# A change to a kernel

A Trainium2 kernel in Tile. Each change is traced through the code before it is run; then its result is given, and at the end why.

## The inputs

From the reference program:

~~~python
D_MODEL = 2048
BATCH = 1
SEQ = 512
DEPTH = 1
CHUNK = 64
QBLOCK = 128
FOX_HEADS = 16
FOX_HEAD_DIM = 64
FOX_WIDTH = FOX_HEADS * FOX_HEAD_DIM
MLA_HEADS = 8
MLA_NOPE_DIM = 128
MLA_ROPE_DIM = 64
MLA_V_DIM = 128
MLA_Q_LORA = 512
MLA_KV_LORA = 256
MLA_QK_DIM = MLA_NOPE_DIM + MLA_ROPE_DIM
MLA_WIDTH = MLA_HEADS * MLA_V_DIM
ROPE_THETA = 10000.0
D_FF = 4 * D_MODEL
LN_EPS = 1e-5
RMS_EPS = 1e-6
N_ADA = 6
IN_SPLITS = (3 * FOX_WIDTH, FOX_HEADS, MLA_Q_LORA, MLA_KV_LORA, MLA_ROPE_DIM, D_MODEL, D_MODEL)
D_IN = sum(IN_SPLITS)
kernel_name = 'hybrid_fox_mla_sqrelu_block'
_drawn_inputs = setup_inputs
def setup_inputs(seed: int = 0) -> dict:
    key = jax.random.key(seed)
    ks = jax.random.split(key, 24)
    beta = (8.0 * DEPTH) ** -0.25
    f32 = jnp.float32
    def nrm(k, shape, fan_in, mult=1.0):
        return jax.random.normal(k, shape, f32) * (fan_in ** -0.5) * mult
    def gain(k, shape):
        return 1.0 + 0.02 * jax.random.normal(k, shape, f32)
    def bias(k, shape):
        return 0.02 * jax.random.normal(k, shape, f32)
    return {
        'x': jax.random.normal(ks[0], (BATCH, SEQ, D_MODEL), f32),
        'c': jax.random.normal(ks[1], (BATCH, D_MODEL), f32),
        'w_ada': nrm(ks[2], (DEPTH, D_MODEL, N_ADA * D_MODEL), D_MODEL),
        'b_ada': bias(ks[3], (DEPTH, N_ADA * D_MODEL)),
        'w_in': nrm(ks[4], (DEPTH, D_MODEL, D_IN), D_MODEL),
        'b_forget': jax.random.uniform(ks[5], (DEPTH, FOX_HEADS), f32, minval=1.0, maxval=5.0),
        'g_q_norm': gain(ks[6], (DEPTH, MLA_Q_LORA)),
        'w_q_up': nrm(ks[7], (DEPTH, MLA_Q_LORA, MLA_HEADS * MLA_QK_DIM), MLA_Q_LORA),
        'g_kv_norm': gain(ks[8], (DEPTH, MLA_KV_LORA)),
        'w_kv_up': nrm(ks[9], (DEPTH, MLA_KV_LORA, MLA_HEADS * (MLA_NOPE_DIM + MLA_V_DIM)), MLA_KV_LORA),
        'w_branch_fox': nrm(ks[10], (DEPTH, FOX_WIDTH, D_MODEL), FOX_WIDTH),
        'w_branch_mla': nrm(ks[11], (DEPTH, MLA_WIDTH, D_MODEL), MLA_WIDTH),
        'w_out': nrm(ks[12], (DEPTH, D_MODEL, D_MODEL), D_MODEL, beta),
        'ln1_g': gain(ks[13], (DEPTH, D_MODEL)),
        'ln1_b': bias(ks[14], (DEPTH, D_MODEL)),
        'w_mlp_up': nrm(ks[15], (DEPTH, D_MODEL, D_FF), D_MODEL),
        'w_mlp_down': nrm(ks[16], (DEPTH, D_FF, D_MODEL), D_FF, beta),
        'ln2_g': gain(ks[17], (DEPTH, D_MODEL)),
        'ln2_b': bias(ks[18], (DEPTH, D_MODEL)),
    }
def setup_inputs(seed=0):
    import zlib
    import numpy as np
    out = dict(_drawn_inputs(seed))
    spreads = {}
    factors = {'g_q_norm': 8.0,
     'w_q_up': 3.512,
     'g_kv_norm': 8.0,
     'ln1_g': 2.758,
     'ln1_b': 2.81,
     'ln2_g': 2.83,
     'ln2_b': 2.843}
    for name, (base, spread) in spreads.items():
        noise = np.random.default_rng([zlib.crc32(name.encode()), seed]).standard_normal(out[name].shape)
        drawn = base * np.exp(spread * noise) if base else spread * noise
        out[name] = __import__('jax').numpy.asarray(drawn.astype(out[name].dtype))
    for name, factor in factors.items():
        out[name] = (out[name] * factor).astype(out[name].dtype)
    return out
~~~

## The kernel

This version passes the check below. Parts that the changes do not touch are left out, as marked.

~~~python
import math
from contextlib import ExitStack
import numpy as np
import concourse.bass as bass
import concourse.tile as tile
from concourse import mybir
from concourse._compat import with_exitstack
F32 = mybir.dt.float32
F32R = mybir.dt.float32r
BF16 = mybir.dt.bfloat16
AF = mybir.ActivationFunctionType
ALU = mybir.AluOpType
AX = mybir.AxisListType
P = 128
S = 512
D = 2048
KT = D // P
NT = S // P
FH = 16
FW = 1024
QL = 512
KVL = 256
RD = 64
MH = 8
DFF = 4 * D
LN_EPS = 1e-5
RMS_EPS = 1e-6
ALPHA = 2.0**0.25
MLA_SCALE = 192.0**-0.5
RB = 3
HB = 4
BIG = 1.0e37
HUGE = 3.0e38
NFB = DFF // 512
OFF_V = 2048
OFF_CQ = 3088
OFF_GA = 3920
OFF_GB = 5968
CONST_F32 = 4 * P + S + S
CONST_BF = 4 * P
def host_constants():
# ... lines 42 to 55 left out
    ).astype(np.float32)
    ang = (pos[:, None] * inv_freq[None, :]).astype(np.float32)
    cos = np.cos(ang).astype(np.float32).T
    sin = np.sin(ang).astype(np.float32).T
# ... lines 60 to 62 left out
    b[:, 0:P] = np.eye(P)
    b[:, P : 2 * P] = np.where(idx[None, :] <= idx[:, None], 0.0, BIG)
    b[:, 2 * P : 3 * P] = np.where(idx[None, :] // 64 <= idx[:, None] // 64, 0.0, BIG)
    b = b[:, : 3 * P]
    return c, b.astype(mybir.dt.np(BF16))
def f(t):
    return t.bitcast(F32)
@with_exitstack
def tile_block(
# ... lines 72 to 81 left out
    g_kv_norm,
    w_kv_up,
    w_branch_fox,
    w_branch_mla,
# ... lines 86 to 95 left out
):
    nc = tc.nc
    PSUM = bass.MemoryType.PSUM
    def pool(name, bufs=1, side="left", space=None):
        st = ExitStack()
        kw = {} if space is None else {"space": space}
        if space is None:
            kw["side"] = side
        p = st.enter_context(tc.tile_pool(name=name, bufs=bufs, reuse_waits="tile", **kw))
        return p, st
    def dram(shape, name):
        return tc.dram_tile(list(shape), F32, name=name)
    gate_d = [dram([P, S], f"gate_d{i}") for i in range(2 * KT)]
    ada_d = [dram([1, 512], f"ada_d{i}") for i in range(8)]
# ... lines 110 to 115 left out
    cc = cp.tile([P, 4 * P], F32, name="cc")
    nc.sync.dma_start(cc, const_f[:, 0 : 4 * P])
    ident = cc[:, 0:P]
    tri = cc[:, P : 2 * P]
    ones = cc[:, 2 * P : 3 * P]
    rotm = cc[:, 3 * P : 4 * P]
    cb = cp.tile([P, 3 * P], BF16, name="cb")
    nc.gpsimd.dma_start(cb, const_b)
    identb = cb[:, 0:P]
    mask_fox = cb[:, P : 2 * P]
    mask_mla = cb[:, 2 * P : 3 * P]
    cols = cp.tile([P, P], F32, name="cols")
    cols2 = cp.tile([P, 8], F32, name="cols2")
    g1c, b1c = cols[:, 96:112], cols[:, 112:128]
    csil = cp.tile([P, KT], F32, name="csil")
    sh2 = cp.tile([P, KT], F32, name="sh2")
    sc2 = cp.tile([P, KT], F32, name="sc2")
    ga2 = cp.tile([P, KT], F32, name="ga2")
    ba2 = cp.tile([P, KT], F32, name="ba2")
    bfb = cp.tile([P, FH], F32, name="bfb")
    b_row = b_ada[0:1, :]
    def bank(name, tag="m", bufs=2, pl=None):
        return (pl or ps).tile([P, 512], F32, name=name, tag=tag, bufs=bufs)
    def gbanks(name, pl=None):
        return [bank(f"{name}_{j}", "g", 6, pl) for j in range(4)]
    def wload(src, nk, ncol, heads=None, out=None):
        raw = wp.tile([P, 1024], F32, name="raw", tag="raw", bufs=RB)
        rv = raw[:, : nk * ncol].rearrange("p (k c) -> p k c", k=nk)
        nc.sync.dma_start(rv, src.rearrange("(k p) c -> p k c", p=P))
        whs, wls = [], []
        for k in range(nk):
            if out is None:
                hi = wp.tile([P, 512], F32R, name="whi", tag="whi", bufs=HB)[:, :ncol]
                lo = wp.tile([P, 512], F32R, name="wlo", tag="wlo", bufs=HB)[:, :ncol]
            else:
                hi, lo = out[k]
            if heads is None:
                parts = [(rv[:, k], hi, lo)]
            else:
                nh, a, b = heads
                s4 = rv[:, k].rearrange("p (h c) -> p h c", h=nh)
                parts = []
                for o0, c0, cw in ((0, 0, a), (nh * a, a, b)):
                    d = [t[:, o0 : o0 + nh * cw].rearrange("p (h c) -> p h c", h=nh) for t in (hi, lo)]
                    parts.append((s4[:, :, c0 : c0 + cw], d[0], d[1]))
            for r_, h_, l_ in parts:
                nc.scalar.copy(h_, r_)
                nc.vector.tensor_sub(l_, r_, f(h_))
            whs.append(hi)
            wls.append(lo)
        return whs, wls
    def mm3(o, ah, al, bh, bl, start, stop):
        nc.tensor.matmul(o, ah, bh, start=start, stop=False)
        nc.tensor.matmul(o, ah, bl, start=False, stop=False)
        nc.tensor.matmul(o, al, bh, start=False, stop=stop)
    def group_fm(w, c0, ncol, acts, kts, name, done, pl=None, cols_=slice(0, S)):
        hold = {}
        def step(i):
            if i == 0:
                hold["b"] = gbanks(name, pl)
            ks = kts[i : i + 2]
            nk = len(ks)
            wh, wl = wload(w[ks[0] * P : (ks[-1] + 1) * P, c0 : c0 + ncol], nk, ncol)
            fin = i + nk == len(kts)
            todo = [(j, kk) for j in range(4) for kk in range(nk)]
            if i + nk < len(kts):
                todo.sort(key=lambda z: z[1])
            for j, kk in todo:
                ah, al = acts[ks[kk]]
                cs = slice(j * P, (j + 1) * P)
                mm3(
                    hold["b"][j][:, cols_], wh[kk][:, cs], wl[kk][:, cs], ah[:, cols_], al[:, cols_],
                    i + kk == 0, fin and kk == nk - 1,
                )
            if fin:
                done(hold["b"])
        return [lambda i=i: step(i) for i in range(0, len(kts), 2)]
    def group_tm(w, c0, ncol, acts, kts, name, done, pl=None, toks=range(NT), spread=1):
        hold = {}
        n = len(kts)
        def step(i):
# ... lines 197 to 199 left out
            ks = kts[i : i + 2]
            nk = len(ks)
            hold["w"].append((i, *wload(w[ks[0] * P : (ks[-1] + 1) * P, c0 : c0 + ncol], nk, ncol)))
            if i // 2 >= n // 2 - spread and i + 2 < n:
                return
            todo = [(b_, ic, kk) for b_ in range(len(toks)) for ic in range(len(hold["w"])) for kk in range(nk)]
            if i + 2 < n:
                todo.sort(key=lambda z: z[1:])
            for b_, ic, kk in todo:
                i0, wh, wl = hold["w"][ic]
                ah, al = acts[kts[i0 + kk] - kts[0]]
                cs = slice(toks[b_] * P, (toks[b_] + 1) * P)
                mm3(
                    hold["b"][b_][:, :ncol], ah[:, cs], al[:, cs], wh[kk], wl[kk],
                    i0 + kk == 0, i0 + kk == n - 1,
                )
            hold["w"] = []
            if i + nk == n:
                done(hold["b"])
        return [lambda i=i: step(i) for i in range(0, n, 2)]
    def merge(*lists, lo=0.0, hi=1.0):
        order = []
        for n, l in enumerate(lists):
            b0, b1 = (lo, hi) if n else (0.0, 1.0)
            order += [(b0 + (i + 0.5) / len(l) * (b1 - b0), n, i) for i in range(len(l))]
        order.sort()
        for _, n, i in order:
            lists[n][i]()
    def rstd(pl, v, n, tag):
        y = pl.tile([P, n], F32, name=f"rs_y_{tag}")
        t = pl.tile([P, n], F32, name=f"rs_t_{tag}")
        nc.scalar.activation(y, v, AF.Sqrt)
        nc.vector.reciprocal(y, y)
        nc.vector.tensor_mul(t, y, y)
        nc.vector.scalar_tensor_tensor(t, t, -0.5, v, ALU.mult, ALU.mult)
        nc.vector.scalar_tensor_tensor(y, t, 1.5, y, ALU.add, ALU.mult)
        return y
    qk_p, st_qk = pool("qk")
    qT = [qk_p.tile([P, S], F32, name=f"qT{i}") for i in range(8)]
    kT = [qk_p.tile([P, S], F32, name=f"kT{i}") for i in range(8)]
    vp, st_v = pool("v")
    v = vp.tile([P, NT, FW], F32, name="v")
    zf = vp.tile([P, NT, FH], F32, name="zf")
    up_, st_u = pool("u", side="right")
    u = [
        (up_.tile([P, S], F32R, name=f"uh{k}"), up_.tile([P, S], F32R, name=f"ul{k}"))
# ... lines 246 to 249 left out
    craw = sp.tile([P, KT], F32, name="craw")
    nc.sync.dma_start(craw, c.rearrange("b (p k) -> (b p) k", p=P))
    rows = sp.tile([P, P], F32, name="rows")
# ... lines 253 to 255 left out
    rows2 = sp.tile([8, P], F32, name="rows2")
# ... lines 257 to 264 left out
    def gemv_steps(cols_at, w, holds, pms=None):
        def step(k0, nk):
            apl = ada_pool["p"]
            rvs = []
            for c0, hold in zip(cols_at, holds):
                if k0 == 0:
                    hold.append(apl.tile([P, 512], F32, name="acc", tag="acc", bufs=3))
                raw = apl.tile([P, 1024], F32, name="araw", tag="araw", bufs=4 if apl is ap_ else 3)
# ... lines 273 to 289 left out
        nk = 1024 // w
        return [lambda k0=k0: step(k0, nk) for k0 in range(0, KT, nk)]
    def gemv_cols(acc, w, n):
        pm = bank(n)
        for j in range(w // P):
            nc.tensor.matmul(
                pm[:, j : j + 1], acc[:, j * P : (j + 1) * P], ones[:, 0:1], start=True, stop=True
            )
        return pm
# ... lines 299 to 301 left out
    def x_step(ka, nk):
        xs = sp.tile([P, NT, 2 * P], F32, name="xs", tag="xs", bufs=2)[:, :, : nk * P]
        nc.sync.dma_start(xs, xv[:, :, ka * P : (ka + nk) * P])
        for kk in range(nk):
            px = bank(f"px{ka + kk}")
            for t in range(NT):
                nc.tensor.transpose(px[:, t * P : (t + 1) * P], xs[:, t, kk * P : (kk + 1) * P], ident)
            xT[ka + kk] = sp.tile([P, S], F32, name=f"xT{ka + kk}", tag="xT", bufs=8)
            nc.scalar.copy(xT[ka + kk], px)
    def mod_steps(bi):
        ka, kb = blocks[bi]
        w = (kb - ka) * P
        nk = kb - ka
# ... lines 315 to 320 left out
        def finish():
            scb = sp.tile([P, 4], F32, name="scb", tag="scb", bufs=2)
            shb = sp.tile([P, 4], F32, name="shb", tag="shb", bufs=2)
            if pms:
                for pm, acc, ofs, dst in ((pms[0], hs[0], KT, scb), (pms[1], hh[0], 0, shb)):
                    for j in range(nk):
                        nc.tensor.matmul(
                            pm[j][:, 0:1], acc[:, j * P : (j + 1) * P], ones[:, 0:1], start=False, stop=True
                        )
                        bc = cols[:, ofs + ka + j : ofs + ka + j + 1]
                        if ofs:
                            nc.vector.scalar_tensor_tensor(
                                dst[:, j : j + 1], pm[j][:, 0:1], 1.0, bc, ALU.add, ALU.add
                            )
                        else:
                            nc.vector.tensor_add(dst[:, j : j + 1], pm[j][:, 0:1], bc)
            else:
                pm = gemv_cols(hs[0], w, f"pms{bi}")
                nc.vector.scalar_tensor_tensor(
                    scb[:, :nk], pm[:, :nk], 1.0, cols[:, KT + ka : KT + kb], ALU.add, ALU.add
                )
                pm = gemv_cols(hh[0], w, f"pmh{bi}")
                nc.vector.tensor_add(shb[:, :nk], pm[:, :nk], cols[:, ka:kb])
            for kt in range(ka, kb):
                j = kt - ka
# ... lines 346 to 348 left out
                nc.vector.tensor_sub(u[kt][1], xT[kt], f(u[kt][0]))
        return steps + [finish]
    def qk_steps(bi):
        ka, kb = blocks[bi]
        steps = []
        for g in range(4):
            def done(banks, g=g):
                scale = -0.125 if g < 2 else 1.0
                for j, dst in enumerate((qT + kT)[4 * g : 4 * g + 4]):
                    if bi == 0:
                        nc.scalar.activation(dst, banks[j], AF.Copy, scale=scale)
                    elif j % 2 == 0:
                        tmp = sp.tile([P, S], F32, name="tmp", tag="tmp", bufs=2)
                        nc.scalar.activation(tmp, banks[j], AF.Copy, scale=scale)
                        nc.gpsimd.tensor_add(dst, dst, tmp)
                    else:
                        nc.vector.scalar_tensor_tensor(dst, banks[j], scale, dst, ALU.mult, ALU.add)
            steps += group_fm(w_in[0], g * 512, 512, u, list(range(ka, kb)), f"qk{bi}_{g}", done)
        return steps
    all_k = list(range(KT))
    v_upto = (0, 1)
    def v_steps(ka, kb):
        steps = []
        for g, (c0, cw) in enumerate(((0, 348), (348, 346), (694, 346))):
            def v_done(banks, g=g, c0=c0, cw=cw):
                c1 = min(c0 + cw, FW)
                for t in range(NT):
                    if ka == 0:
                        nc.scalar.copy(v[:, t, c0:c1], banks[t][:, : c1 - c0])
                    else:
                        nc.vector.tensor_add(v[:, t, c0:c1], banks[t][:, : c1 - c0], v[:, t, c0:c1])
                    if g == 2:
                        nc.vector.tensor_add(
                            zf[:, t, :], banks[t][:, FW - c0 : cw], bfb if ka == 0 else zf[:, t, :]
                        )
            steps += group_tm(
                w_in[0], OFF_V + c0, cw, u[ka:kb], all_k[ka:kb], f"v{ka}_{g}", v_done
            )
        return steps
    steps = mod_steps(0)
    merge(steps[:-1])
    pc = bank("pc")
    nc.tensor.transpose(pc[:, 0:P], rows, ident)
    nc.tensor.transpose(pc[:, P : P + 6], rows2[0:6, :], ident[0:6, 0:6])
    nc.vector.tensor_copy(cols, pc[:, 0:P])
    nc.vector.tensor_copy(cols2[:, 0:6], pc[:, P : P + 6])
    steps[-1]()
    for bi in range(len(blocks)):
        if bi + 1 < len(blocks):
            merge(
                qk_steps(bi) + (v_steps(*blocks[bi]) if bi in v_upto else []),
                mod_steps(bi + 1),
                hi=0.8,
            )
        else:
            merge(qk_steps(bi))
    merge(v_steps(4, KT))
    st_s.close()
    st_a.close()
    lp, st_l = pool("lat")
    cq = [
        (lp.tile([P, S], F32R, name=f"cqh{k}"), lp.tile([P, S], F32R, name=f"cql{k}")) for k in range(4)
    ]
    ckv = [
        (lp.tile([P, S], F32R, name=f"ckh{k}"), lp.tile([P, S], F32R, name=f"ckl{k}")) for k in range(2)
    ]
    krh = lp.tile([P, S], F32R, name="krh")
    krl = lp.tile([P, S], F32R, name="krl")
    rope = lp.tile([P, 2 * S], F32, name="rope")
    nc.gpsimd.dma_start(rope, const_f[:, 4 * P :])
    cosT, sinT = rope[:, 0:S], rope[:, S : 2 * S]
    ncum = lp.tile([P, NT, FH], F32, name="ncum")
    tp, st_t = pool("lat_tmp", side="right")
    at = [tp.tile([P, 896], F32, name=f"at{t}") for t in range(NT)]
    ss = tp.tile([P, 2, NT], F32, name="ss")
    for g in range(2):
        def a_done(banks, g=g):
            for t in range(NT):
                nc.scalar.copy(at[t][:, 416 * g : 416 * (g + 1)], banks[t][:, :416])
        merge(group_tm(w_in[0], OFF_CQ + 416 * g, 416, u, all_k, f"a{g}", a_done))
    e = tp.tile([P, NT, FH], F32, name="e")
    w1 = tp.tile([P, NT, FH], F32, name="w1")
    t1 = tp.tile([P, NT, FH], F32, name="t1")
    l1 = tp.tile([P, NT, FH], F32, name="l1")
# ... lines 433 to 445 left out
    for t in range(NT):
        for j in range(t + 1):
            nc.tensor.matmul(
                pcum[:, t * FH : (t + 1) * FH], tri if j == t else ones, zf[:, j, :],
                start=(j == 0), stop=(j == t),
            )
    cum = tp.tile([P, NT, FH], F32, name="cum")
# ... lines 453 to 455 left out
    for t in range(NT):
        nc.tensor.transpose(pct[0:FH, t * P : (t + 1) * P], cum[:, t, :], ident)
    cumT = tp.tile([FH, S], F32, name="cumT")
    nc.vector.tensor_copy(cumT, pct[0:FH, :])
    nc.gpsimd.dma_start(cum_d, cumT)
    junk = tp.tile([P, 512], F32, name="junk")
    for t in range(NT):
# ... lines 463 to 473 left out
    for k in range(6):
        pt = bank(f"lt{k}")
        for t in range(NT):
            nc.tensor.transpose(pt[:, t * P : (t + 1) * P], at[t][:, k * P : (k + 1) * P], ident)
        dh, dl = cq[k] if k < 4 else ckv[k - 4]
        gcol = cols2[:, k : k + 1]
        nc.scalar.activation(dh, pt, AF.Copy, scale=gcol)
        nc.vector.scalar_tensor_tensor(dl, pt, gcol, f(dh), ALU.mult, ALU.subtract)
    def apply_rope(pl, src, pr, name):
        nc.tensor.matmul(pr, rotm, src, start=True, stop=True)
        t = pl.tile([P, S], F32, name=f"{name}_t", tag="db", bufs=2)
        nc.vector.tensor_mul(t, pr, sinT)
        nc.vector.tensor_mul(src, src, cosT)
        nc.vector.tensor_add(src, src, t)
    pkr = bank("pkr")
    for t in range(NT):
        nc.tensor.transpose(pkr[:, t * P : (t + 1) * P], at[t][:, 768:896], ident)
    kr = tp.tile([P, S], F32, name="kr")
    nc.scalar.copy(kr, pkr)
    apply_rope(tp, kr, bank("pkr2"), "kr")
    nc.scalar.copy(krh, kr)
    nc.vector.tensor_sub(krl, kr, f(krh))
    st_t.close()
    gp, st_g = pool("gates", side="right")
    ada_pool["p"], st_a = pool("ada2", side="right")
    def bg_ada(*which):
        holds = [[] for _ in which]
        def finish():
            for (vi, blk), (acc,) in zip(which, holds):
                n = f"bg{vi}_{blk}"
                if vi in (1, 2):
# ... lines 505 to 507 left out
                    if vi == 1:
                        nc.vector.tensor_add(sh2[:, k0 : k0 + 4], pm[:, 0:4], bc)
                    else:
                        nc.vector.scalar_tensor_tensor(
                            sc2[:, k0 : k0 + 4], pm[:, 0:4], 1.0, bc, ALU.add, ALU.add
                        )
                else:
                    pm = bank(n, pl=psl["p"] or ps)
                    nc.tensor.matmul(pm[0:1, :], ones[:, 0:1], acc, start=True, stop=True)
                    br = ada_pool["p"].tile([1, 512], F32, name="br", tag="br", bufs=1)
                    nc.sync.dma_start(br, b_row[:, (2 + vi) * D + blk * 512 : (2 + vi) * D + (blk + 1) * 512])
                    nc.vector.tensor_add(br, br, pm[0:1, :])
                    nc.gpsimd.dma_start(ada_d[(vi // 3) * 4 + blk], br)
        return gemv_steps([(2 + vi) * D + blk * 512 for vi, blk in which], 512, holds) + [finish]
    gate_steps, bg_steps = [], []
    for g in range(8):
        def g_done(banks, g=g):
            for j in range(4):
                sg = gp.tile([P, S], F32, name="sg", tag="sg", bufs=3)
                nc.scalar.activation(sg, banks[j], AF.Sigmoid)
                nc.gpsimd.dma_start(gate_d[4 * g + j], sg)
        gate_steps += group_fm(w_in[0], OFF_GA + 512 * g, 512, u, all_k, f"g{g}", g_done, ps)
    for vi in (1, 2, 0):
# ... lines 531 to 540 left out
    psa, st_psa = pool("psa", space=PSUM)
    fp, st_f = pool("att", side="right")
    def hilo(shape, name):
        return tuple(fp.tile(shape, F32R, name=f"{name}{n}") for n in "hl")
    qn = [hilo([P, S], f"qn{j}") for j in range(2)]
    kn = [hilo([P, S], f"kn{j}") for j in range(2)]
    vmh, vml = hilo([P, NT, 2, P], "vm")
    qrz = [hilo([P, S], f"qr{j}") for j in range(2)]
    PT_OFF = (0, 512, 896, 1152)
    PTH = [fp.tile([P, 1408], F32R, name=f"pth{i}") for i in range(2)]
    PTL = [fp.tile([P, 1408], F32R, name=f"ptl{i}") for i in range(2)]
    for i in range(2):
        nc.gpsimd.memset(f(PTH[i][:, 1152:1280]), 0.0)
        nc.gpsimd.memset(f(PTL[i][:, 1152:1280]), 0.0)
    qz = [hilo([P, S], f"qz{j}") for j in range(2)]
    for par in range(2):
        for t in qrz[par] + qz[par]:
            nc.gpsimd.memset(f(t[RD * (1 - par) : RD * (2 - par), :]), 0.0)
    PB = 4
    LAG = (1, 3, 6)
    def p_transpose(pt, i, slot, name):
        tr = bank(f"{name}_tr", tag="tr", bufs=2, pl=psa)
        for j in range(i + 1):
            nc.tensor.transpose(tr[:, j * P : (j + 1) * P], pt[:, j * P : (j + 1) * P], ident)
        for j0 in range(0, i + 1, 2):
            if j0 == i:
                sv = tr[:, j0 * P : (j0 + 1) * P]
                dh, dl = (t[slot][:, PT_OFF[j0] : PT_OFF[j0] + P] for t in (PTH, PTL))
            else:
                b0, step = ((i - 1) * P, 3 * P) if j0 == 0 else (PT_OFF[2], 2 * P)
                sv = tr[:, j0 * P : (j0 + 2) * P].rearrange("p (j q) -> p j q", j=2)
                dh, dl = (
                    t[slot][:, b0 : b0 + 2 * step].rearrange("p (j q) -> p j q", j=2)[:, :, P : 2 * P]
                    for t in (PTH, PTL)
                )
            nc.scalar.copy(dh, sv)
            nc.vector.tensor_sub(dl, sv, f(dh))
    def pv(vh, vl, slot, name):
        o = bank(f"{name}_pv", tag="pv", bufs=1, pl=psa)
        for j in range(NT):
            c0 = min(j, 2) * P
            pc_ = slice(PT_OFF[j], PT_OFF[j] + S - c0)
            mm3(o[:, c0:S], vh[:, j, :], vl[:, j, :], PTH[slot][:, pc_], PTL[slot][:, pc_], j == 0, j == NT - 1)
        return o
    def fox_prep(pr):
        kh = fp.tile([P, S], F32R, name=f"kh{pr}", tag="kh", bufs=2)
        kl = fp.tile([P, S], F32R, name=f"kl{pr}", tag="kl", bufs=2)
        nc.scalar.copy(kh, kT[pr])
        nc.vector.tensor_sub(kl, kT[pr], f(kh))
        vh = fp.tile([P, NT, P], F32R, name=f"vh{pr}", tag="vh", bufs=2)
        vl = fp.tile([P, NT, P], F32R, name=f"vl{pr}", tag="vl", bufs=2)
        vs = v[:, :, pr * P : (pr + 1) * P]
        nc.scalar.copy(vh, vs)
        nc.gpsimd.tensor_sub(vl, vs, f(vh))
        return kh, kl, vh, vl
    fox_state = {}
    def fox_units(h):
        pr, par = divmod(h, 2)
        rows_ = slice(RD * par, RD * (par + 1))
        qh, ql = qz[par]
        def prep():
            if par == 0:
                fox_state[pr] = fox_prep(pr)
            nc.scalar.copy(qh[rows_, :], qT[pr][rows_, :])
            nc.vector.tensor_sub(ql[rows_, :], qT[pr][rows_, :], f(qh[rows_, :]))
            ck = fp.tile([P, S], F32, name=f"ck{h}", tag="ck", bufs=2)
            nc.sync.dma_start(ck, cum_d[h : h + 1, :].broadcast_to([P, S]))
            fox_state["ck", h] = ck
        def scores(i):
            kh, kl, _, _ = fox_state[pr]
            ck = fox_state["ck", h]
            n = (i + 1) * P
            nn = max(n, 256)
            nm = f"f{h}_{i}"
            db = fp.tile([P, S], F32, name=f"{nm}_db", tag="db", bufs=2)
            nc.gpsimd.tensor_add(db[:, :n], ck[:, :n], ncum[:, i, h : h + 1].broadcast_to([P, n]))
            sc = bank(f"{nm}_sc", tag="sc", bufs=2, pl=psa)
            qs = slice(i * P, (i + 1) * P)
            mm3(sc[:, :nn], qh[:, qs], ql[:, qs], kh[:, :nn], kl[:, :nn], True, False)
            nc.tensor.matmul(sc[:, qs], identb, mask_fox, start=False, stop=True)
            pt = fp.tile([P, S], F32, name=f"{nm}_p", tag="p", bufs=PB)
            mx = fp.tile([P, 1], F32, name=f"{nm}_mx", tag="mx", bufs=6)
            nc.vector.tensor_tensor_reduce(
                pt[:, :n], sc[:, :n], db[:, :n], 1.0, HUGE, ALU.add, ALU.min, accum_out=mx
            )
            return pt, mx, pt[:, :n]
        def tail(slot):
            _, _, vh, vl = fox_state[pr]
            o = pv(vh, vl, slot, f"f{h}")
            nc.scalar.copy(qT[pr][rows_, :], o[rows_, :])
        return prep, scores, tail, f"f{h}"
    def mla_up(m):
        upb = [bank(f"qu{m}_{j}", tag="up", bufs=3, pl=psa) for j in range(3)]
        for k0 in (0, 2):
            wh, wl = wload(w_q_up[0][k0 * P : (k0 + 2) * P, m * 384 : (m + 1) * 384], 2, 384, (2, P, RD))
            for j in range(3):
                for kk in range(2):
                    ah, al = cq[k0 + kk]
                    cs = slice(j * P, (j + 1) * P)
                    mm3(upb[j], wh[kk][:, cs], wl[kk][:, cs], ah, al, k0 + kk == 0, k0 + kk == 3)
        for j in range(2):
            qh, ql = qn[j]
            nc.scalar.activation(qh, upb[j], AF.Copy, scale=-MLA_SCALE)
            nc.vector.scalar_tensor_tensor(ql, upb[j], -MLA_SCALE, f(qh), ALU.mult, ALU.subtract)
        qr = fp.tile([P, S], F32, name=f"qr{m}", tag="db", bufs=2)
        nc.scalar.activation(qr, upb[2], AF.Copy, scale=-MLA_SCALE)
        apply_rope(fp, qr, bank(f"qrr{m}", tag="up", bufs=3, pl=psa), f"qr{m}")
        for j in range(2):
            rows_ = slice(RD * j, RD * (j + 1))
            nc.scalar.copy(qrz[j][0][rows_, :], qr[rows_, :])
            nc.vector.tensor_sub(qrz[j][1][rows_, :], qr[rows_, :], f(qrz[j][0][rows_, :]))
        wh, wl = wload(w_kv_up[0][:, m * 512 : (m + 1) * 512], 2, 512, (2, P, P))
        for j in range(2):
            o = bank(f"ku{m}_{j}", tag="up", bufs=3, pl=psa)
            for kk in range(2):
                cs = slice(j * P, (j + 1) * P)
                mm3(o, wh[kk][:, cs], wl[kk][:, cs], ckv[kk][0], ckv[kk][1], kk == 0, kk == 1)
            kh, kl = kn[j]
            nc.scalar.copy(kh, o)
            nc.vector.tensor_sub(kl, o, f(kh))
        for t0 in range(0, NT, 2):
            o = bank(f"vu{m}_{t0}", tag="up", bufs=3, pl=psa)
            for t in (t0, t0 + 1):
                ov = o[:, (t - t0) * 256 : (t - t0 + 1) * 256]
                for kk in range(2):
                    ts_ = slice(t * P, (t + 1) * P)
                    mm3(
                        ov, ckv[kk][0][:, ts_], ckv[kk][1][:, ts_], wh[kk][:, 256:512], wl[kk][:, 256:512],
                        kk == 0, kk == 1,
                    )
            dh = vmh[:, t0 : t0 + 2].rearrange("p t h c -> p (t h c)")
            dl = vml[:, t0 : t0 + 2].rearrange("p t h c -> p (t h c)")
            nc.scalar.copy(dh, o)
            nc.vector.tensor_sub(dl, o, f(dh))
    def mla_units(h):
        m, j = divmod(h, 2)
        def prep():
            pass
        def scores(i):
            n = (i + 1) * P
            nn = max(n, 256)
            nm = f"m{h}_{i}"
            sc = bank(f"{nm}_sc", tag="sc", bufs=2, pl=psa)
            qs = slice(i * P, (i + 1) * P)
            mm3(sc[:, :nn], qn[j][0][:, qs], qn[j][1][:, qs], kn[j][0][:, :nn], kn[j][1][:, :nn], True, False)
            mm3(sc[:, :nn], qrz[j][0][:, qs], qrz[j][1][:, qs], krh[:, :nn], krl[:, :nn], False, False)
            nc.tensor.matmul(sc[:, qs], identb, mask_mla, start=False, stop=True)
            pt = fp.tile([P, S], F32, name=f"{nm}_p", tag="p", bufs=PB)
            mx = fp.tile([P, 1], F32, name=f"{nm}_mx", tag="mx", bufs=6)
            nc.vector.tensor_reduce(mx, sc[:, :n], axis=AX.X, op=ALU.min)
            return pt, mx, sc[:, :n]
        def tail(slot):
            o = pv(vmh[:, :, j, :], vml[:, :, j, :], slot, f"m{h}")
            nc.scalar.copy(kT[h], o)
        return prep, scores, tail, f"m{h}"
    order = [("up", 0)]
    for m in range(3):
# ... lines 698 to 701 left out
    step_no = 0
    def advance(force=False):
        nonlocal step_no
        step_no += 1
        while pend and (pend[0][0] <= step_no or force):
            pend.pop(0)[1]()
    def later(lag, fn):
        pend.append((step_no + lag, fn))
        pend.sort(key=lambda z: z[0])
    nh = 0
    for kind, n_ in order:
        if kind == "up":
            mla_up(n_)
            continue
        prep, scores, tail, hn = (fox_units if kind == "f" else mla_units)(n_)
        prep()
        slot = nh % 2
        nh += 1
        for i in range(NT):
            advance()
            pt, mx, src = scores(i)
            n = (i + 1) * P
            rsum = fp.tile([P, 1], F32, name=f"{hn}_{i}_rs", tag="rsum", bufs=6)
            nc.scalar.activation(pt[:, :n], src, AF.Exp, bias=mx, scale=-1.0, accum_out=rsum)
            def norm(pt=pt, rsum=rsum, n=n, nm=f"{hn}_{i}"):
                rinv = fp.tile([P, 1], F32, name=f"{nm}_ri", tag="rinv", bufs=6)
                nc.vector.reciprocal(rinv, rsum)
                nc.vector.tensor_scalar_mul(pt[:, :n], pt[:, :n], rinv)
            later(LAG[0], norm)
            later(LAG[1], lambda pt=pt, i=i, slot=slot, nm=f"{hn}_{i}": p_transpose(pt, i, slot, nm))
        later(LAG[2], lambda tail=tail, slot=slot: tail(slot))
    advance(True)
    st_f.close()
    st_psa.close()
    warm = cp.tile([P, 1], F32, name="warm")
# ... lines 737 to 742 left out
    def y_tiles(n):
        return [tuple(yp.tile([P, S], F32R, name=f"{n}{c_}{k}") for c_ in "hl") for k in range(8)]
    def y_split(dst, src):
        nc.scalar.copy(dst[0], src)
        nc.vector.tensor_sub(dst[1], src, f(dst[0]))
    yf, ym = y_tiles("yf"), y_tiles("ym")
    for k in range(8):
        y_split(yf[k], qT[k])
    y_steps = [lambda k=k: y_split(ym[k], kT[k]) for k in range(8)]
    st_qk.close()
    mp, st_m = pool("merged")
    mg = [
        (mp.tile([P, S], F32R, name=f"mgh{k}"), mp.tile([P, S], F32R, name=f"mgl{k}")) for k in range(KT)
# ... lines 756 to 761 left out
    for g in range(4):
        m1s = []
        def fox_done(banks, g=g, m1s=m1s):
            for j in range(4):
                s1 = bp.tile([P, S], F32, name="s1", tag="s1", bufs=2)
                nc.gpsimd.dma_start(s1, gate_d[4 * g + j])
                m1 = bp.tile([P, S], F32, name="m1", tag="m1", bufs=5)
                nc.vector.tensor_mul(m1, banks[j], s1)
                m1s.append(m1)
        def mla_done(banks, g=g, m1s=m1s):
            for j in range(4):
                s2 = bp.tile([P, S], F32, name="s2", tag="s2", bufs=2)
                nc.gpsimd.dma_start(s2, gate_d[KT + 4 * g + j])
                m2 = bp.tile([P, S], F32, name="m2", tag="m2", bufs=2)
                nc.vector.tensor_mul(m2, banks[j], s2)
                nc.vector.tensor_add(m2, m2, m1s[j])
                mh, ml = mg[4 * g + j]
                nc.scalar.copy(mh, m2)
                nc.vector.tensor_sub(ml, m2, f(mh))
# ... lines 781 to 789 left out
    res = [rp.tile([P, D], F32, name=f"res{t}") for t in range(NT)]
    st1 = [rp.tile([P, 4, 6], F32, name=f"st1_{t}") for t in range(NT)]
# ... lines 792 to 795 left out
    def o_done(banks, g, toks):
        op = opp["p"]
        cs = slice(g * 512, (g + 1) * 512)
        g1b = op.tile([P, 512], F32, name="g1b", tag="g1b", bufs=1)
        nc.sync.dma_start(g1b, ada_d[g].broadcast_to([P, 512]))
        for bk, t in zip(banks, toks):
            tm = op.tile([P, 512], F32, name="tm", tag="tm", bufs=2)
            nc.vector.tensor_mul(tm, bk, g1b)
            nc.vector.scalar_tensor_tensor(res[t][:, cs], res[t][:, cs], ALPHA, tm, ALU.mult, ALU.add)
            nc.vector.bn_stats(st1[t][:, g, :], res[t][:, cs])
    def out_steps(g, toks, spread=1):
        return group_tm(
            w_out[0], g * 512, 512, mg, all_k, f"o{g}_{toks[0]}", lambda b_: o_done(b_, g, toks), ps, toks, spread
        )
    def normalise(t):
        mv = rp.tile([P, 2], F32, name=f"mv1_{t}")
        nc.vector.bn_aggr(mv, st1[t])
        ve = rp.tile([P, 1], F32, name=f"ve1_{t}")
        nc.vector.tensor_scalar_add(ve, mv[:, 1:2], LN_EPS)
        y = rstd(rp, ve, 1, f"n1{t}")
        nc.vector.tensor_scalar(res[t], res[t], mv[:, 0:1], y, ALU.subtract, ALU.mult)
    def u2_steps(half):
        hs_ = slice(half * 256, half * 256 + 256)
        def step(k):
            pt = bank(f"yt{half}_{k}", pl=ps)
            for kk in (k, k + 1):
# ... lines 822 to 826 left out
                tt = opp["p"].tile([P, 256], F32, name="tt", tag="tt", bufs=3)
# ... lines 828 to 840 left out
    u2 = [
        (u2p.tile([P, S], F32R, name=f"u2h{k}"), u2p.tile([P, S], F32R, name=f"u2l{k}")) for k in range(KT)
# ... lines 843 to 849 left out
    def mlp_up(fb, half=None, hs=None):
        hs = [] if hs is None else hs
        ts_ = slice(0, S) if half is None else slice(half * 256, half * 256 + 256)
        def done(banks):
            for j in range(4):
                if len(hs) == j:
                    hs.append([hp.tile([P, S], F32R, name=n, tag=n, bufs=6) for n in ("hh", "hl")])
                hh, hl = hs[j]
                r = hp.tile([P, S], F32, name="r", tag="r", bufs=4)
                nc.scalar.activation(r[:, ts_], banks[j][:, ts_], AF.Relu)
                nc.vector.tensor_mul(r[:, ts_], r[:, ts_], banks[j][:, ts_])
                nc.scalar.copy(hh[:, ts_], r[:, ts_])
                nc.vector.tensor_sub(hl[:, ts_], r[:, ts_], f(hh[:, ts_]))
        return hs, group_fm(w_mlp_up[0], fb * 512, 512, u2, all_k, f"u{fb}_{half}", done, ps, ts_)
    prev, steps = mlp_up(0, 0)
    merge(steps, u2_steps(1), lo=0.1, hi=0.9)
    st_o.close()
    merge(mlp_up(0, 1, prev)[1])
    acc = [hp.tile([P, D], F32, name=f"macc{t}") for t in range(NT)]
    g2b = hp.tile([P, D], F32, name="g2b")
# ... lines 870 to 873 left out
            def done(banks, g=g):
                cs = slice(g * 512, (g + 1) * 512)
                for t in range(NT):
                    ac = acc[t][:, cs]
                    if fb == 0:
                        nc.vector.tensor_copy(ac, banks[t])
                    else:
                        nc.vector.tensor_add(ac, ac, banks[t])
                    if fb == NFB - 2:
                        nc.gpsimd.tensor_mul(ac, ac, g2b[:, cs])
                        nc.gpsimd.tensor_add(res[t][:, cs], res[t][:, cs], ac)
# ... lines 885 to 889 left out
    def residual(cb):
        cs = slice(cb * 512, (cb + 1) * 512)
        g1t = hp.tile([P, 512], F32, name=f"g1t{cb}", tag="r", bufs=4)
        b1t = hp.tile([P, 512], F32, name=f"b1t{cb}", tag="r", bufs=4)
        nc.gpsimd.dma_start(g1t, ln1_g[0:1, cs].broadcast_to([P, 512]))
        nc.gpsimd.dma_start(b1t, ln1_b[0:1, cs].broadcast_to([P, 512]))
        nc.scalar.mul(g1t, g1t, ALPHA)
        nc.scalar.mul(b1t, b1t, ALPHA)
        for t in range(NT):
            nc.vector.tensor_mul(res[t][:, cs], res[t][:, cs], g1t)
            nc.vector.tensor_add(res[t][:, cs], res[t][:, cs], b1t)
# ... lines 901 to 910 left out
    g2t = ep.tile([P, D], F32, name="g2t")
    b2t = ep.tile([P, D], F32, name="b2t")
# ... lines 913 to 916 left out
    for g in range(4):
        for k0 in (0, 2):
            wts[g, k0] = wload(
# ... lines 920 to 922 left out
                else [[lw.tile([P, 512], F32R, name=f"lw{n}{g}_{k0}_{k}") for n in "hl"] for k in range(2)],
            )
    for t in range(NT):
        st = ep.tile([P, 4, 6], F32, name=f"st2_{t}")
# ... lines 927 to 937 left out
        mv = ep.tile([P, 2], F32, name=f"mv2_{t}")
        nc.vector.bn_aggr(mv, st)
        ve = ep.tile([P, 1], F32, name=f"ve2_{t}")
        nc.vector.tensor_scalar_add(ve, mv[:, 1:2], LN_EPS)
        y = rstd(ep, ve, 1, f"n2{t}")
        nm = ep.tile([P, 1], F32, name=f"nm2_{t}")
# ... lines 944 to 958 left out
_INS = [
# ... lines 960 to 962 left out
def kernel(**inputs):
# ... lines 964 to 970 left out
    for name, a in feed:
        arrays[f"in_{name}_dram"] = a
        args.append(
            nc.dram_tensor(f"in_{name}_dram", a.shape, mybir.dt.from_np(a.dtype), kind="ExternalInput").ap()
        )
    args.append(nc.dram_tensor("out_0_dram", (1, S, D), F32, kind="ExternalOutput").ap())
# ... lines 977 to 981 left out
~~~

## The check

Each version is built for the chip and then run in the instruction-level simulator with its race detector on. The run must end, and the outputs must be finite and agree with the reference within bounds. A version can fail by a data race, a semaphore race, a deadlock, NaN or inf, wrong values, a read of memory that it has not written, or a refusal by the build. The simulator fills memory that was never written with NaN and refuses most reads of bytes that still belong to an earlier tile. Tile gives a tile its slot at its first write; tiles of one tag take their slots in the order in which the code first writes them, while other ready work may be reordered; a deadlock over slots is found when the kernel is built.

## Change 1, to the kernel above

~~~diff
--- before.py
+++ after.py
@@ -141,7 +141,16 @@
     def wload(src, nk, ncol, heads=None, out=None):
         raw = wp.tile([P, 1024], F32, name="raw", tag="raw", bufs=RB)
         rv = raw[:, : nk * ncol].rearrange("p (k c) -> p k c", k=nk)
-        nc.sync.dma_start(rv, src.rearrange("(k p) c -> p k c", p=P))
+        sv = src.rearrange("(k p) c -> p k c", p=P)
+        if heads is None:
+            nc.sync.dma_start(rv, sv)
+        else:
+            nh, a, b = heads
+            for k in range(nk):
+                s4 = sv[:, k].rearrange("p (h c) -> p h c", h=nh)
+                for o0, c0, cw in ((0, 0, a), (nh * a, a, b)):
+                    d = rv[:, k, o0 : o0 + nh * cw].rearrange("p (h c) -> p h c", h=nh)
+                    nc.sync.dma_start(d, s4[:, :, c0 : c0 + cw])
         whs, wls = [], []
         for k in range(nk):
             if out is None:
@@ -149,18 +158,8 @@
                 lo = wp.tile([P, 512], F32R, name="wlo", tag="wlo", bufs=HB)[:, :ncol]
             else:
                 hi, lo = out[k]
-            if heads is None:
-                parts = [(rv[:, k], hi, lo)]
-            else:
-                nh, a, b = heads
-                s4 = rv[:, k].rearrange("p (h c) -> p h c", h=nh)
-                parts = []
-                for o0, c0, cw in ((0, 0, a), (nh * a, a, b)):
-                    d = [t[:, o0 : o0 + nh * cw].rearrange("p (h c) -> p h c", h=nh) for t in (hi, lo)]
-                    parts.append((s4[:, :, c0 : c0 + cw], d[0], d[1]))
-            for r_, h_, l_ in parts:
-                nc.scalar.copy(h_, r_)
-                nc.vector.tensor_sub(l_, r_, f(h_))
+            nc.scalar.copy(hi, rv[:, k])
+            nc.vector.tensor_sub(lo, rv[:, k], f(hi))
             whs.append(hi)
             wls.append(lo)
         return whs, wls
@@ -412,8 +411,8 @@
     ckv = [
         (lp.tile([P, S], F32R, name=f"ckh{k}"), lp.tile([P, S], F32R, name=f"ckl{k}")) for k in range(2)
     ]
-    krh = lp.tile([P, S], F32R, name="krh")
-    krl = lp.tile([P, S], F32R, name="krl")
+    HALF = (slice(0, RD), slice(RD, 2 * RD))
+    krp = [lp.tile([P, S], F32R, name=f"krp{j}") for j in range(2)]
     rope = lp.tile([P, 2 * S], F32, name="rope")
     nc.gpsimd.dma_start(rope, const_f[:, 4 * P :])
     cosT, sinT = rope[:, 0:S], rope[:, S : 2 * S]
@@ -491,8 +490,9 @@
     kr = tp.tile([P, S], F32, name="kr")
     nc.scalar.copy(kr, pkr)
     apply_rope(tp, kr, bank("pkr2"), "kr")
-    nc.scalar.copy(krh, kr)
-    nc.vector.tensor_sub(krl, kr, f(krh))
+    for j in range(2):
+        nc.scalar.copy(krp[j][HALF[j], :], kr[HALF[j], :])
+        nc.vector.tensor_sub(krp[1 - j][HALF[j], :], kr[HALF[j], :], f(krp[j][HALF[j], :]))
     st_t.close()
     gp, st_g = pool("gates", side="right")
     ada_pool["p"], st_a = pool("ada2", side="right")
@@ -545,19 +545,16 @@
     qn = [hilo([P, S], f"qn{j}") for j in range(2)]
     kn = [hilo([P, S], f"kn{j}") for j in range(2)]
     vmh, vml = hilo([P, NT, 2, P], "vm")
-    qrz = [hilo([P, S], f"qr{j}") for j in range(2)]
+    qrq = hilo([P, S], "qr")
+    qrl = fp.tile([P, S], F32R, name="qrlo")
     PT_OFF = (0, 512, 896, 1152)
     PTH = [fp.tile([P, 1408], F32R, name=f"pth{i}") for i in range(2)]
     PTL = [fp.tile([P, 1408], F32R, name=f"ptl{i}") for i in range(2)]
     for i in range(2):
         nc.gpsimd.memset(f(PTH[i][:, 1152:1280]), 0.0)
         nc.gpsimd.memset(f(PTL[i][:, 1152:1280]), 0.0)
-    qz = [hilo([P, S], f"qz{j}") for j in range(2)]
-    for par in range(2):
-        for t in qrz[par] + qz[par]:
-            nc.gpsimd.memset(f(t[RD * (1 - par) : RD * (2 - par), :]), 0.0)
     PB = 4
-    LAG = (1, 3, 6)
+    LAG = (2, 3, 6)
     def p_transpose(pt, i, slot, name):
         tr = bank(f"{name}_tr", tag="tr", bufs=2, pl=psa)
         for j in range(i + 1):
@@ -592,22 +589,23 @@
         vs = v[:, :, pr * P : (pr + 1) * P]
         nc.scalar.copy(vh, vs)
         nc.gpsimd.tensor_sub(vl, vs, f(vh))
-        return kh, kl, vh, vl
+        qh = fp.tile([P, S], F32R, name=f"qh{pr}", tag="qh", bufs=2)
+        ql = fp.tile([P, S], F32R, name=f"ql{pr}", tag="ql", bufs=2)
+        nc.scalar.copy(qh, qT[pr])
+        nc.vector.tensor_sub(ql, qT[pr], f(qh))
+        return kh, kl, vh, vl, qh, ql
     fox_state = {}
     def fox_units(h):
         pr, par = divmod(h, 2)
-        rows_ = slice(RD * par, RD * (par + 1))
-        qh, ql = qz[par]
+        rows_ = HALF[par]
         def prep():
             if par == 0:
                 fox_state[pr] = fox_prep(pr)
-            nc.scalar.copy(qh[rows_, :], qT[pr][rows_, :])
-            nc.vector.tensor_sub(ql[rows_, :], qT[pr][rows_, :], f(qh[rows_, :]))
             ck = fp.tile([P, S], F32, name=f"ck{h}", tag="ck", bufs=2)
             nc.sync.dma_start(ck, cum_d[h : h + 1, :].broadcast_to([P, S]))
             fox_state["ck", h] = ck
         def scores(i):
-            kh, kl, _, _ = fox_state[pr]
+            kh, kl, _, _, qh, ql = fox_state[pr]
             ck = fox_state["ck", h]
             n = (i + 1) * P
             nn = max(n, 256)
@@ -616,7 +614,7 @@
             nc.gpsimd.tensor_add(db[:, :n], ck[:, :n], ncum[:, i, h : h + 1].broadcast_to([P, n]))
             sc = bank(f"{nm}_sc", tag="sc", bufs=2, pl=psa)
             qs = slice(i * P, (i + 1) * P)
-            mm3(sc[:, :nn], qh[:, qs], ql[:, qs], kh[:, :nn], kl[:, :nn], True, False)
+            mm3(sc[:, :nn], qh[rows_, qs], ql[rows_, qs], kh[rows_, :nn], kl[rows_, :nn], True, False)
             nc.tensor.matmul(sc[:, qs], identb, mask_fox, start=False, stop=True)
             pt = fp.tile([P, S], F32, name=f"{nm}_p", tag="p", bufs=PB)
             mx = fp.tile([P, 1], F32, name=f"{nm}_mx", tag="mx", bufs=6)
@@ -625,7 +623,7 @@
             )
             return pt, mx, pt[:, :n]
         def tail(slot):
-            _, _, vh, vl = fox_state[pr]
+            _, _, vh, vl, _, _ = fox_state[pr]
             o = pv(vh, vl, slot, f"f{h}")
             nc.scalar.copy(qT[pr][rows_, :], o[rows_, :])
         return prep, scores, tail, f"f{h}"
@@ -646,26 +644,28 @@
         nc.scalar.activation(qr, upb[2], AF.Copy, scale=-MLA_SCALE)
         apply_rope(fp, qr, bank(f"qrr{m}", tag="up", bufs=3, pl=psa), f"qr{m}")
         for j in range(2):
-            rows_ = slice(RD * j, RD * (j + 1))
-            nc.scalar.copy(qrz[j][0][rows_, :], qr[rows_, :])
-            nc.vector.tensor_sub(qrz[j][1][rows_, :], qr[rows_, :], f(qrz[j][0][rows_, :]))
-        wh, wl = wload(w_kv_up[0][:, m * 512 : (m + 1) * 512], 2, 512, (2, P, P))
+            own, oth = HALF[j], HALF[1 - j]
+            nc.scalar.copy(qrq[j][own, :], qr[own, :])
+            nc.scalar.copy(qrq[j][oth, :], qr[own, :])
+            nc.vector.tensor_sub(qrl[own, :], qr[own, :], f(qrq[j][own, :]))
+        wh, wl = wload(w_kv_up[0][:, m * 512 : (m + 1) * 512], 2, 512)
         for j in range(2):
             o = bank(f"ku{m}_{j}", tag="up", bufs=3, pl=psa)
             for kk in range(2):
-                cs = slice(j * P, (j + 1) * P)
+                cs = slice(j * 256, j * 256 + P)
                 mm3(o, wh[kk][:, cs], wl[kk][:, cs], ckv[kk][0], ckv[kk][1], kk == 0, kk == 1)
             kh, kl = kn[j]
             nc.scalar.copy(kh, o)
             nc.vector.tensor_sub(kl, o, f(kh))
+        wv = [[w_.rearrange("p (h c) -> p h c", h=2)[:, :, P : 2 * P] for w_ in l] for l in (wh, wl)]
         for t0 in range(0, NT, 2):
             o = bank(f"vu{m}_{t0}", tag="up", bufs=3, pl=psa)
             for t in (t0, t0 + 1):
-                ov = o[:, (t - t0) * 256 : (t - t0 + 1) * 256]
+                ov = o[:, (t - t0) * 256 : (t - t0 + 1) * 256].rearrange("p (h c) -> p h c", h=2)
                 for kk in range(2):
                     ts_ = slice(t * P, (t + 1) * P)
                     mm3(
-                        ov, ckv[kk][0][:, ts_], ckv[kk][1][:, ts_], wh[kk][:, 256:512], wl[kk][:, 256:512],
+                        ov, ckv[kk][0][:, ts_], ckv[kk][1][:, ts_], wv[0][kk], wv[1][kk],
                         kk == 0, kk == 1,
                     )
             dh = vmh[:, t0 : t0 + 2].rearrange("p t h c -> p (t h c)")
@@ -674,6 +674,7 @@
             nc.vector.tensor_sub(dl, o, f(dh))
     def mla_units(h):
         m, j = divmod(h, 2)
+        rr = HALF[j]
         def prep():
             pass
         def scores(i):
@@ -683,7 +684,8 @@
             sc = bank(f"{nm}_sc", tag="sc", bufs=2, pl=psa)
             qs = slice(i * P, (i + 1) * P)
             mm3(sc[:, :nn], qn[j][0][:, qs], qn[j][1][:, qs], kn[j][0][:, :nn], kn[j][1][:, :nn], True, False)
-            mm3(sc[:, :nn], qrz[j][0][:, qs], qrz[j][1][:, qs], krh[:, :nn], krl[:, :nn], False, False)
+            nc.tensor.matmul(sc[:, :nn], qrq[j][:, qs], krp[j][:, :nn], start=False, stop=False)
+            nc.tensor.matmul(sc[:, :nn], qrl[rr, qs], krp[j][rr, :nn], start=False, stop=False)
             nc.tensor.matmul(sc[:, qs], identb, mask_mla, start=False, stop=True)
             pt = fp.tile([P, S], F32, name=f"{nm}_p", tag="p", bufs=PB)
             mx = fp.tile([P, 1], F32, name=f"{nm}_mx", tag="mx", bufs=6)
~~~

### Trace

1. The hunks, in order.
- `wload`, load: with `heads`, one DMA per (k, part) now permutes columns on the way into `raw`; without, the same single DMA.
- `wload`, split: one ScalarE copy and one VectorE subtract per k over all `ncol` columns.
- `krh`/`krl` become `krp[0..1]`, same size; `HALF` is two 64-row slices.
- Rope keys: `krp` gets hi in its own half and lo in the other.
- Attention pool: `qrz` (4 tiles) becomes `qrq` (2) plus `qrl` (1); `qz` (4) and its memsets go; `LAG[0]` goes from 1 to 2.
- `fox_prep`: new tags `qh` and `ql`, bufs 2.
- Fox scores: contraction over 64 rows instead of 128 with zeros.
- `mla_up`: fills `qrq` and `qrl`; the kv load loses `heads`; key slices and value views move.
- MLA scores: three full rope matmuls become one full and one of 64 rows.

2. `wload` with `(2, P, RD)`, `nk`=2, `ncol`=384. `rv` is [128, 2, 384]; `sv[:, k]` is [128, 384], viewed as (2, 192). Part one: `o0`=0, `c0`=0, `cw`=128, so source columns 0:128 and 192:320 go to 0:256. Part two: `o0`=256, `c0`=128, `cw`=64, so 128:192 and 320:384 go to 256:384. All 384 columns are written for k=0 and k=1 before `nc.scalar.copy(hi, rv[:, k])`. The layout in `hi` equals the old one. Each destination steps partitions in dim 0 only, the last dim is contiguous, and there is no cast, so HWDGE is legal. The four DMAs are disjoint, and Tile tracks each write of `raw`, so the copy waits for both parts of its k. DMAs on one queue do not complete in order, and nothing here relies on that.

3. The kv load has no `heads`: columns are head 0 key 0:128, value 128:256, head 1 key 256:384, value 384:512. Key slice `slice(j * 256, j * 256 + P)` gives 0:128 and 256:384. `wv` takes `[:, :, P : 2 * P]` of the (2, 256) view: 128:256 and 384:512. `ov` is [128, 2, 128] over contiguous columns 0:256 or 256:512 of the bank, with head h at h·128, the order that `vmh[:, :, j, :]` expects. The moving operand has 256 elements and both views are [128, 2, 128]. Is it legal? The partition is dim 0, later dims are element steps, and 256 is below 512. Two groups share this bank in sequence, each finishing before the next starts; t0+1 clears bits, not data, and t0 adds nothing afterwards.

4. Who writes `krp`? j=0: `krp[0][0:64]` = hi, `krp[1][0:64]` = lo. j=1: `krp[1][64:128]` = hi, `krp[0][64:128]` = lo. All four halves are written. `kr` has 128 rows, transposed from `at[t][:, 768:896]`; the second copy of the 64 rope columns would be filled in left-out lines. The old code multiplied `qrz[1]`, nonzero only in rows 64:128, by `krh`, so those rows already had to hold the rope key. Lower and upper halves therefore agree, and lo of one half pairs with hi of the other.

5. `qrq[j]`: own half gets hi of `qr[own]`, the other half gets the same by `nc.scalar.copy(qrq[j][oth, :], qr[own, :])`. Can ScalarE read partitions 0:64 and write 64:128? An operand carries its own start address, and the channel count, 64, is shared; starts are 0 and 64. The Trainium skill's SBUF page describes an operand as its own start address with one active-channel count per instruction, which this copy fits. The VectorE subtract has both inputs and output on the same half, so no quadrant mismatch.

6. The MLA product. `qrq[0]`ᵀ`krp[0]`: rows 0:64 give hi·hi, rows 64:128 give hi·lo. Then `qrl[rr]` with `krp[j][rr]` gives lo·hi. For j=1, rows 64:128 of `krp[1]` are hi and rows 0:64 lo, so the same sum. `qrl` is one tile: half 0 for head 0, half 1 for head 1, each written in its j pass. These are exactly the three old terms; no flag changes, since `start` was True in the `qn` group and the mask still stops.

7. Fox product. `qh[rows_, qs]` [64, 128] and `kh[rows_, :nn]` [64, nn] start together at 0 or 64, as the row tile needs. The old zero rows added nothing, so the sum is unchanged. Suspicion: do different row tiles write one bank at once, a PSUM collision? The skill's PSUM page names writes from different row tiles of one tiling mode. One `sc` group uses only rows 0:64 or only 64:128, then the 128-row mask matmul. Head h+1 writes the same bank only after the last read of the previous tenant has released it; the neighbouring `sc` buffer is another bank. In MLA, one 64-row matmul sits between full-array ones. Two distinct partial row tiles never meet in one bank.

8. `fox_prep` runs at par=0 and reads all of `qT[pr]`. Is `qT[pr]` overwritten before? The only printed writer here is the tail of heads 2·pr and 2·pr+1, issued after their scores. Head 2·pr's tail overwrites rows 0:64 of `qT`, while head 2·pr+1 reads from `qh`/`ql`, already split. Two buffers per tag: pair pr+2 reuses pair pr's slot, after the odd head's scores were emitted. Its `vh` is read by a tail 6 steps after the last score. With head steps 1-4, 5-8, the tail of head 1 comes at step 14; pair 2's prep comes before step 17 at the earliest. No slot cycle. The tuple is unpacked with six names in `scores` and `tail`.

9. `LAG` = (2, 3, 6). Step s writes `pt`; `norm` is called at s+2, `p_transpose` at s+3, both in `advance` before that step's `scores`. At s+3 the norm of s+1 and the transpose of s run; norm s ran at s+2. `p` has 4 slots; s+4 reuses the slot of s, whose transpose is already written. `rsum` has 6 slots: s+6 is beyond the read at s+2. In `advance(True)`, sorting by due time keeps norm s (s+2) ahead of transpose s (s+3). The `PTH` slot order is untouched since lags 3 and 6 stay.

10. Leftover names and space. `krh`, `krl`, `qz`, `qrz` have no printed use left; the order-building lines 698 to 701 are left out. Tiles named `qrh`, `qrl` and `qrlo` differ, and `qh`/`ql` are fresh tags. Space at 2048 bytes a tile: minus 8 (`qz`, `qrz`), plus 3, plus 4 (2 tags × 2 bufs): one tile less. The removed memsets covered only rows that nothing reads now; `PTH`/`PTL` memsets stay.

11. Weighing. No step leaves a fault. The riskiest new access is the 64-row matmul into a shared score bank beside 128-row ones, closed by `rows_ = HALF[par]` and `rr = HALF[j]` keeping one row tile per bank group; next is the partition-shifting copy into `qrq[j][oth, :]`. A remaining doubt is a builder rule on float32r operands with 64 rows or 3-D views, on which the Trainium skill does not say. The forecast is a pass.

Verdict before the run: it passes the check (chance of passing: 86 in 100).

### Result

The version passed the check.

## Why change 1 passed

A near version deadlocked:

~~~text
DeadlockException: Deadlock detected!
Tile qrl_6481 (needed by I-6571, InstTensorCopy from kernel.py::653) is waiting for a slot of tag 'qrl' (without tag= or offset=, a tile's tag is its name) of pool 'att' (bufs=1); all of that tag's slots are held by qrl_6482.
Tile qq2_0_7353 (needed by I-7358, InstTensorCopy from kernel.py::597) is waiting for a slot of tag 'qq0' of pool 'att' (bufs=1); all of that tag's slots are held by qq1_0_6997.
Tile kp3_0_7766 (needed by I-7771, InstTensorCopy from kernel.py::595) is waiting for a slot of tag 'kp0' of pool 'att' (bufs=2); all of that tag's slots are held by kp1_0_6995, kp2_0_7351.
[cut]
~~~

From that version to this one (the hunks that bear on the fault; 5 others are left out):

~~~diff
--- before.py
+++ after.py
@@ -547,5 +547,5 @@
     vmh, vml = hilo([P, NT, 2, P], "vm")
     qrq = hilo([P, S], "qr")
-    qrl = fp.tile([P, S], F32R, name="qrl")
+    qrl = fp.tile([P, S], F32R, name="qrlo")
     PT_OFF = (0, 512, 896, 1152)
     PTH = [fp.tile([P, 1408], F32R, name=f"pth{i}") for i in range(2)]
~~~

The place most easily broken is a tile's name. `hilo([P, S], "qr")` builds names with `f"{name}{n}"` for n in "hl", so `qrq[1]` is named `qrl`. The passing version calls the separate low-part tile `name="qrlo"`.

The near version called it `name="qrl"`. The message states the rule: "without tag= or offset=, a tile's tag is its name", here with `bufs=1`. Two tiles that live together then share one slot.

In `mla_up`, j=0 writes `qrq[0]` twice and then `qrl[own, :]`, so the separate tile takes the slot first. At j=1 the ScalarE copy into `qrq[1]` needs that slot. The holder cannot release it, because the j=1 subtract into `qrl` reads `f(qrq[j][own, :])`, and the later MLA scores read `qrl`. This matches `qrl_6481` waiting, in an InstTensorCopy, on `qrl_6482`; which of the two j=1 copies is I-6571 is likely the first, and not printed.

The waits of `qq2_0_7353` and `kp3_0_7766` likely follow from work queued behind this one; no run isolates them. Tile found the deadlock while building, so that version gave no program for a chip.

The trace in hindsight. Step 10 decided it: "Tiles named `qrh`, `qrl` and `qrlo` differ" closes the collision, although the trace ranked row tiles as riskier. It did not spell out that name is tag.

Step 11 is false in "keeping one row tile per bank group": a fox group has three 64-row matmuls and a 128-row mask matmul; an MLA group has five 128-row matmuls and one 64-row.

These counts hold on recount: 8 tiles removed, 7 added; norm at s+2 before transpose at s+3.

Step 4's second rope copy and step 8's head order rested on left-out lines. The pass settles, for the checker, the 64-row and 3-D float32r operands and the partition-shifting copy; on the chip they are not run.

To carry over. When a change adds an untagged tile to a pool with `bufs=1`, expand every generated name in that pool, such as a helper's "h" and "l" suffixes, and check that no two untagged tiles alive together get the same name, since the name is then the tag.
